# A change to a kernel

A Trainium2 kernel in Tile. Each change is traced through the code before it is run; then its result is given, and at the end why.

## The reference

~~~python
import jax, jax.numpy as jnp
from jax import lax
import numpy as np
D_MODEL = 2048
BATCH = 1
SEQ = 256
DEPTH = 1
N_MIXERS = 2
EXPAND = 2
BRANCH_WIDTH = EXPAND * D_MODEL
SC_WIDTH = 3
LRU_CONV_WIDTH = 4
LRU_HEAD_DIM = 256
LRU_HEADS = BRANCH_WIDTH // LRU_HEAD_DIM
RGLRU_C = 8.0
N_CONV_LAYERS = (DEPTH + 1) // N_MIXERS
N_LRU_LAYERS = DEPTH // N_MIXERS
EPS = 1e-6
kernel_name = "hybrid_shortconv_rglru_adaln"
def rmsnorm(x, g):
    xf = x.astype(jnp.float32)
    y = xf * lax.rsqrt(jnp.mean(xf * xf, axis=-1, keepdims=True) + EPS)
    return (y * g.astype(jnp.float32)).astype(x.dtype)
def adaln(h, c, w, b):
    mod = jnp.einsum('bd,df->bf', jax.nn.silu(c), w) + b
    shift, scale, gate = jnp.split(mod, 3, axis=-1)
    h = h * (1.0 + scale[:, None, :]) + shift[:, None, :]
    return h, gate
def causal_depthwise_conv(u, w):
    width, e = w.shape
    rhs = w[:, None, :].astype(u.dtype)
    return lax.conv_general_dilated(
        u, rhs, window_strides=(1,), padding=[(width - 1, 0)],
        dimension_numbers=('NWC', 'WIO', 'NWC'), feature_group_count=e)
def short_conv_mixer(h, w_in, conv_w, w_out):
    proj = jnp.einsum('bsd,de->bse', h, w_in)
    b_gate, c_gate, v, g = jnp.split(proj, 4, axis=-1)
    u = causal_depthwise_conv(c_gate * v, conv_w)
    y = b_gate * u * jax.nn.silu(g)
    return jnp.einsum('bse,ed->bsd', y, w_out)
def _linear_recurrence_combine(left, right):
    a_l, b_l = left
    a_r, b_r = right
    return a_l * a_r, a_r * b_l + b_r
def rglru_mixer(h, w_in, conv_w, conv_b, w_a, b_a, w_x, b_x, lam, w_out):
    proj = jnp.einsum('bsd,de->bse', h, w_in)
    v, g = jnp.split(proj, 2, axis=-1)
    v = causal_depthwise_conv(v, conv_w) + conv_b
    bsz, seq, e = v.shape
    n_heads, head_dim = w_a.shape[0], w_a.shape[1]
    vh = v.reshape(bsz, seq, n_heads, head_dim)
    r = jax.nn.sigmoid(jnp.einsum('bshi,hij->bshj', vh, w_a) + b_a).reshape(bsz, seq, e)
    i = jax.nn.sigmoid(jnp.einsum('bshi,hij->bshj', vh, w_x) + b_x).reshape(bsz, seq, e)
    log_a = -RGLRU_C * r.astype(jnp.float32) * jax.nn.softplus(-lam.astype(jnp.float32))
    a = jnp.exp(log_a)
    norm_mult = jnp.sqrt(-jnp.expm1(2.0 * log_a))
    b = norm_mult * (i * v).astype(jnp.float32)
    _, hs = lax.associative_scan(_linear_recurrence_combine, (a, b), axis=1)
    y = hs.astype(h.dtype) * jax.nn.silu(g)
    return jnp.einsum('bse,ed->bsd', y, w_out)
def setup_inputs(seed: int = 0) -> dict:
    key = jax.random.key(seed)
    ks = jax.random.split(key, 24)
    D, E, H, Dh = D_MODEL, BRANCH_WIDTH, LRU_HEADS, LRU_HEAD_DIM
    nA, nB = N_CONV_LAYERS, N_LRU_LAYERS
    f32 = jnp.float32
    n = lambda k, shape, s: jax.random.normal(k, shape, f32) * s
    x = jax.random.normal(ks[0], (BATCH, SEQ, D), f32)
    c = jax.random.normal(ks[1], (BATCH, D), f32)
    norm_g = 1.0 + n(ks[2], (DEPTH, D), 0.02)
    ada_w = n(ks[3], (DEPTH, D, 3 * D), 0.5 * D ** -0.5)
    ada_b = n(ks[4], (DEPTH, 3 * D), 0.02)
    sc_w_in = n(ks[5], (nA, D, 4 * E), D ** -0.5)
    sc_conv_w = n(ks[6], (nA, SC_WIDTH, E), SC_WIDTH ** -0.5)
    sc_w_out = n(ks[7], (nA, E, D), E ** -0.5)
    lru_w_in = n(ks[8], (nB, D, 2 * E), D ** -0.5)
    lru_conv_w = n(ks[9], (nB, LRU_CONV_WIDTH, E), LRU_CONV_WIDTH ** -0.5)
    lru_conv_b = n(ks[10], (nB, E), 0.02)
    lru_w_a = n(ks[11], (nB, H, Dh, Dh), Dh ** -0.5)
    lru_b_a = n(ks[12], (nB, H, Dh), 0.02)
    lru_w_x = n(ks[13], (nB, H, Dh, Dh), Dh ** -0.5)
    lru_b_x = n(ks[14], (nB, H, Dh), 0.02)
    a_pow_c = jax.random.uniform(ks[15], (nB, E), f32, minval=0.9, maxval=0.999)
    a0 = a_pow_c ** (1.0 / RGLRU_C)
    lru_lambda = jnp.log(a0) - jnp.log1p(-a0)
    lru_w_out = n(ks[16], (nB, E, D), E ** -0.5)
    final_g = 1.0 + n(ks[17], (D,), 0.02)
    return {
        "x": x, "c": c, "norm_g": norm_g, "ada_w": ada_w, "ada_b": ada_b,
        "sc_w_in": sc_w_in, "sc_conv_w": sc_conv_w, "sc_w_out": sc_w_out,
        "lru_w_in": lru_w_in, "lru_conv_w": lru_conv_w, "lru_conv_b": lru_conv_b,
        "lru_w_a": lru_w_a, "lru_b_a": lru_b_a, "lru_w_x": lru_w_x, "lru_b_x": lru_b_x,
        "lru_lambda": lru_lambda, "lru_w_out": lru_w_out, "final_g": final_g,
    }
def reference(x, c, norm_g, ada_w, ada_b, sc_w_in, sc_conv_w, sc_w_out,
              lru_w_in, lru_conv_w, lru_conv_b, lru_w_a, lru_b_a, lru_w_x, lru_b_x,
              lru_lambda, lru_w_out, final_g):
    for layer in range(DEPTH):
        j = layer // N_MIXERS
        h = rmsnorm(x, norm_g[layer])
        h, gate = adaln(h, c, ada_w[layer], ada_b[layer])
        if layer % N_MIXERS == 0:
            y = short_conv_mixer(h, sc_w_in[j], sc_conv_w[j], sc_w_out[j])
        else:
            y = rglru_mixer(h, lru_w_in[j], lru_conv_w[j], lru_conv_b[j],
                            lru_w_a[j], lru_b_a[j], lru_w_x[j], lru_b_x[j],
                            lru_lambda[j], lru_w_out[j])
        x = x + gate[:, None, :] * y
    return rmsnorm(x, final_g)
_drawn_inputs = setup_inputs
def setup_inputs(seed=0):
    import zlib
    import numpy as np
    out = dict(_drawn_inputs(seed))
    spreads = {}
    factors = {'norm_g': 5.944, 'ada_b': 2.767, 'final_g': 2.829}
    for name, (base, spread) in spreads.items():
        noise = np.random.default_rng([zlib.crc32(name.encode()), seed]).standard_normal(out[name].shape)
        drawn = base * np.exp(spread * noise) if base else spread * noise
        out[name] = __import__('jax').numpy.asarray(drawn.astype(out[name].dtype))
    for name, factor in factors.items():
        out[name] = (out[name] * factor).astype(out[name].dtype)
    return out
~~~

## The kernel

This version passes the check below.

~~~python
from contextlib import ExitStack
import concourse.bass as bass
import concourse.tile as tile
from concourse import mybir
from concourse._compat import with_exitstack
from concourse.masks import make_identity
F32 = mybir.dt.float32
F32R = mybir.dt.float32r
AF = mybir.ActivationFunctionType
ALU = mybir.AluOpType
P = 128
D = 2048
E = 4096
T = 256
KT = D // P
NCT = E // P
TT = T // P
EPS = 1e-6
NS = 12
HALF = 6
GROUPS = [2, 2, 3, 4, 5]
SLOT = 2048
@with_exitstack
def short_conv_layer(ctx: ExitStack, tc: tile.TileContext, x, c, norm_g, ada_w, ada_b, w_in, conv_w, w_out, final_g, out):
    nc = tc.nc
    PSUM = bass.MemoryType.PSUM
    const = ctx.enter_context(tc.tile_pool(name="const", bufs=1))
    wpool = ctx.enter_context(tc.tile_pool(name="wpool", bufs=3))
    psum = ctx.enter_context(tc.tile_pool(name="psum", bufs=6, space=PSUM))
    hpool = ctx.enter_context(tc.tile_pool(name="hpool", bufs=1, side="right"))
    rows1 = const.tile([80, P], F32, tag="rows1", name="rows1")
    rows2 = const.tile([96, P], F32, tag="rows2", name="rows2")
    nc.sync.dma_start(rows1[0:16, :], c.rearrange("o (k p) -> (o k) p", p=P))
    nc.sync.dma_start(rows1[16:32, :], norm_g.rearrange("o (k p) -> (o k) p", p=P))
    nc.sync.dma_start(rows1[32:80, :], ada_b.rearrange("o (k p) -> (o k) p", p=P))
    nc.sync.dma_start(rows2[:, :], conv_w.rearrange("w (k p) -> (w k) p", p=P))
    xt = []
    for t in range(TT):
        xx = wpool.tile([P, SLOT], F32, tag="raw", name=f"x{t}", bufs=5)
        nc.sync.dma_start(xx, x[t * P : (t + 1) * P, :])
        xt.append(xx)
    ident = const.tile([P, P], F32, tag="ident", name="ident")
    make_identity(nc, ident)
    ones = const.tile([P, P], F32, tag="ones", name="ones")
    nc.vector.memset(ones, 1.0)
    eps_t = const.tile([P, 1], F32, tag="eps", name="eps_t")
    nc.vector.memset(eps_t, EPS)
    ssq = const.tile([P, TT], F32, tag="ssq", name="ssq")
    rstd = const.tile([P, TT], F32, tag="rstd", name="rstd")
    for t in range(TT):
        junk = wpool.tile([P, SLOT], F32, tag="raw", name=f"junk{t}", bufs=5)
        nc.scalar.activation(junk, xt[t], AF.Square, accum_out=ssq[:, t : t + 1])
    nc.scalar.activation(rstd, ssq, AF.Sqrt, bias=eps_t, scale=1.0 / D)
    nc.vector.reciprocal(rstd, rstd)
    for t in range(TT):
        nc.vector.tensor_scalar_mul(xt[t], xt[t], rstd[:, t : t + 1])
    vec = const.tile([P, 80], F32, tag="vec", name="vec")
    cw = const.tile([P, 96], F32, tag="cw", name="cw")
    for rows, n, dst in ((rows1, 80, vec), (rows2, 96, cw)):
        tp = psum.tile([P, 512], F32, tag="sm", name="tp_v", bufs=2)
        nc.tensor.transpose(tp[:, :n], rows[:n, :], ident[:n, :n])
        nc.vector.tensor_copy(dst, tp[:, :n])
    sc_ = const.tile([P, KT], F32, tag="silu", name="silu_c")
    nc.scalar.activation(sc_, vec[:, 0:16], AF.Silu)
    gT = vec[:, 16:32]
    b_shift = vec[:, 32:48]
    b_scale = vec[:, 48:64]
    shift = const.tile([P, KT], F32, tag="shift", name="shift")
    scale = const.tile([P, KT], F32, tag="scale", name="scale")
    hT = hpool.tile([P, KT, 2 * T], F32R, tag="big", name="hT")
    n_split = [0]
    def split(raw, n, pool_share=0):
        hi = wpool.tile([P, SLOT], F32R, tag="hi", name="hi")
        lo = wpool.tile([P, SLOT], F32R, tag="lo", name="lo")
        n_split[0] += 1
        eng = nc.gpsimd if pool_share and n_split[0] % pool_share == 0 else nc.vector
        nc.scalar.copy(hi[:, :n], raw[:, :n])
        eng.tensor_tensor(out=lo[:, :n], in0=raw[:, :n], in1=hi[:, :n].bitcast(F32), op=ALU.subtract)
        return hi, lo
    def mm_in(dst, wh, wl, k, first, last, whole_first):
        hh = hT[:, k, 0:T]
        hl = hT[:, k, T : 2 * T]
        nc.tensor.matmul(dst, wh, hh, start=first and whole_first, stop=False, skip_group_check=True)
        nc.tensor.matmul(dst, wh, hl, start=False, stop=False, skip_group_check=True)
        nc.tensor.matmul(dst, wl, hh, start=False, stop=last, skip_group_check=True)
    def conv(ct, u, cv):
        nc.scalar.activation(u, cv, AF.Copy, scale=cw[:, 64 + ct : 65 + ct])
        nc.vector.scalar_tensor_tensor(
            out=u[:, 1:T], in0=cv[:, 0 : T - 1], scalar=cw[:, 32 + ct : 33 + ct], in1=u[:, 1:T], op0=ALU.mult, op1=ALU.add
        )
        nc.vector.scalar_tensor_tensor(
            out=u[:, 2:T], in0=cv[:, 0 : T - 2], scalar=cw[:, ct : ct + 1], in1=u[:, 2:T], op0=ALU.mult, op1=ALU.add
        )
    accp = tc.alloc_tile_pool(name="accp", bufs=1, side="right")
    acc = accp.tile([P, 4, NS, T], F32, tag="acc", name="acc")
    adap = tc.alloc_tile_pool(name="adap", bufs=2)
    k0 = 0
    for g, nk in enumerate(GROUPS):
        w = nk * P
        kk = {2: 8, 3: 4, 4: 4, 5: 2}[nk]
        gv = adap.tile([P, 2, 5 * P], F32, tag="gv", name="gv")
        for part in range(2):
            col = part * D + k0 * P
            for j in range(0, KT, kk):
                at = adap.tile([P, SLOT], F32, tag="at", name="at", bufs=3)
                at3 = at[:, : kk * w].rearrange("p (k f) -> p k f", k=kk)
                nc.sync.dma_start(at3, ada_w[0, j * P : (j + kk) * P, col : col + w].rearrange("(k p) f -> p k f", p=P))
                for i in range(kk):
                    s = sc_[:, j + i : j + i + 1]
                    if j + i == 0:
                        nc.vector.tensor_scalar_mul(gv[:, part, :w], at3[:, i, :], s)
                    else:
                        nc.vector.scalar_tensor_tensor(
                            out=gv[:, part, :w], in0=at3[:, i, :], scalar=s, in1=gv[:, part, :w], op0=ALU.mult, op1=ALU.add
                        )
        ps = psum.tile([P, 512], F32, tag="sm", name="ps_g", bufs=2)
        for part in range(2):
            for i in range(nk):
                j = part * nk + i
                nc.tensor.matmul(ps[:, j : j + 1], gv[:, part, i * P : (i + 1) * P], ones[:, 0:1], start=True, stop=True)
        ks = slice(k0, k0 + nk)
        nc.vector.tensor_tensor(out=shift[:, ks], in0=ps[:, 0:nk], in1=b_shift[:, ks], op=ALU.add)
        nc.vector.tensor_tensor(out=scale[:, ks], in0=ps[:, nk : 2 * nk], in1=b_scale[:, ks], op=ALU.add)
        nc.vector.scalar_tensor_tensor(
            out=scale[:, ks], in0=scale[:, ks], scalar=1.0, in1=gT[:, ks], op0=ALU.add, op1=ALU.mult
        )
        for k in range(k0, k0 + nk):
            tp = psum.tile([P, 512], F32, tag="sm", name="tp_h", bufs=2)
            for t in range(TT):
                nc.tensor.transpose(tp[:, t * P : (t + 1) * P], xt[t][:, k * P : (k + 1) * P], ident)
            hf = const.tile([P, T], F32, tag="hf", name="hf", bufs=2)
            nc.vector.tensor_scalar(
                out=hf, in0=tp[:, :T], scalar1=scale[:, k : k + 1], scalar2=shift[:, k : k + 1], op0=ALU.mult, op1=ALU.add
            )
            nc.scalar.copy(hT[:, k, 0:T], hf)
            nc.vector.tensor_tensor(out=hT[:, k, T : 2 * T], in0=hf, in1=hT[:, k, 0:T].bitcast(F32), op=ALU.subtract)
        for half in range(NS // HALF):
            for q in (1, 2, 3, 0):
                col = q * E + half * HALF * P
                banks = [psum.tile([P, 512], F32, tag="mm", name="mm_s") for _ in range(HALF // 2)]
                for s0 in range(0, nk, 2):
                    sk = min(2, nk - s0)
                    n = sk * HALF * P
                    raw = wpool.tile([P, SLOT], F32, tag="raw", name="raw", bufs=5)
                    r = (k0 + s0) * P
                    nc.sync.dma_start(
                        raw[:, :n].rearrange("p (k f) -> p k f", k=sk),
                        w_in[0, r : r + sk * P, col : col + HALF * P].rearrange("(k p) f -> p k f", p=P),
                    )
                    hi, lo = split(raw, n, 3)
                    for i in range(sk):
                        for m in range(HALF):
                            o = (i * HALF + m) * P
                            dst = banks[m // 2][:, (m % 2) * T : (m % 2 + 1) * T]
                            mm_in(dst, hi[:, o : o + P], lo[:, o : o + P], k0 + s0 + i, s0 + i == 0, s0 + i == nk - 1, m % 2 == 0)
                for b in range(HALF // 2):
                    a = acc[:, q, half * HALF + 2 * b : half * HALF + 2 * b + 2, :].rearrange("p a t -> p (a t)")
                    if g == 0:
                        nc.scalar.copy(a, banks[b])
                    else:
                        nc.vector.tensor_tensor(out=a, in0=banks[b], in1=a, op=ALU.add)
        k0 += nk
    adap.release()
    ysp = ctx.enter_context(tc.tile_pool(name="ysp", bufs=1))
    ys = ysp.tile([P, NS, 2, T], F32R, tag="ys", name="ys")
    for ct in range(0, NS, 2):
        cq, vq, gq, bq = (acc[:, q, ct : ct + 2, :] for q in (1, 2, 3, 0))
        nc.gpsimd.tensor_tensor(out=cq, in0=cq, in1=vq, op=ALU.mult)
        nc.scalar.activation(gq, gq, AF.Silu)
        for j in range(2):
            conv(ct + j, vq[:, j, :], cq[:, j, :])
        nc.gpsimd.tensor_tensor(out=gq, in0=gq, in1=bq, op=ALU.mult)
        nc.vector.tensor_tensor(out=vq, in0=vq, in1=gq, op=ALU.mult)
        nc.scalar.copy(ys[:, ct : ct + 2, 0, :], vq)
        nc.vector.tensor_tensor(
            out=ys[:, ct : ct + 2, 1, :], in0=vq, in1=ys[:, ct : ct + 2, 0, :].bitcast(F32), op=ALU.subtract
        )
    accp.release()
    yrp = ctx.enter_context(tc.tile_pool(name="yrp", bufs=1, side="right"))
    tmp = ctx.enter_context(tc.tile_pool(name="tmp", bufs=1))
    yr = yrp.tile([P, NCT - NS, 2, T], F32R, tag="yr", name="yr")
    gate = yrp.tile([P, D], F32, tag="gate", name="gate")
    nc.sync.dma_start(gate, ada_b[0:1, 2 * D : 3 * D].partition_broadcast(P))
    gate_todo = [(dc, j) for dc in range(4) for j in range(0, KT, 4)]
    gacc = [None]
    def gate_piece():
        if not gate_todo:
            return
        dc, j = gate_todo.pop(0)
        at = wpool.tile([P, SLOT], F32, tag="raw", name="at_g", bufs=5)
        at3 = at.rearrange("p (k f) -> p k f", k=4)
        col = 2 * D + dc * 512
        nc.sync.dma_start(at3, ada_w[0, j * P : (j + 4) * P, col : col + 512].rearrange("(k p) f -> p k f", p=P))
        if j == 0:
            gacc[0] = tmp.tile([P, 512], F32, tag="gacc", name="gacc")
        ga = gacc[0]
        for i in range(4):
            s = sc_[:, j + i : j + i + 1]
            if j + i == 0:
                nc.vector.tensor_scalar_mul(ga, at3[:, i, :], s)
            else:
                nc.vector.scalar_tensor_tensor(out=ga, in0=at3[:, i, :], scalar=s, in1=ga, op0=ALU.mult, op1=ALU.add)
        if j + 4 == KT:
            ps = psum.tile([P, 512], F32, tag="sm", name="ps_gate", bufs=2)
            nc.tensor.matmul(ps, ones, ga, start=True, stop=True)
            gd = gate[:, dc * 512 : (dc + 1) * 512]
            nc.vector.tensor_tensor(out=gd, in0=ps, in1=gd, op=ALU.add)
    KP = 8
    n_piece = 0
    for ct in range(NS, NCT, 2):
        got = {}
        for q in (1, 2, 3, 0):
            bank = psum.tile([P, 512], F32, tag="mm", name="mm_b")
            col = q * E + ct * P
            for kp in range(0, KT, KP):
                raw = wpool.tile([P, SLOT], F32, tag="raw", name="raw", bufs=5)
                nc.sync.dma_start(
                    raw.rearrange("p (k f) -> p k f", k=KP),
                    w_in[0, kp * P : (kp + KP) * P, col : col + 2 * P].rearrange("(k p) f -> p k f", p=P),
                )
                hi, lo = split(raw, SLOT)
                for m in range(2):
                    for i in range(KP):
                        o = (i * 2 + m) * P
                        mm_in(bank[:, m * T : (m + 1) * T], hi[:, o : o + P], lo[:, o : o + P], kp + i, kp + i == 0, kp + i == KT - 1, m == 0)
                n_piece += 1
                if n_piece % 4 == 2:
                    gate_piece()
            if q == 1:
                cv = tmp.tile([P, 2 * T], F32, tag="cv", name="cv", bufs=2)
                nc.scalar.copy(cv, bank)
            elif q == 2:
                nc.vector.tensor_tensor(out=cv, in0=bank, in1=cv, op=ALU.mult)
                u = tmp.tile([P, 2, T], F32, tag="u", name="u")
                for j in range(2):
                    conv(ct + j, u[:, j, :], cv[:, j * T : (j + 1) * T])
            elif q == 3:
                sg = tmp.tile([P, 2, T], F32, tag="sg", name="sg")
                nc.scalar.activation(sg, bank.rearrange("p (a t) -> p a t", a=2), AF.Silu)
                nc.gpsimd.tensor_tensor(out=u, in0=u, in1=sg, op=ALU.mult)
            else:
                y0 = ct - NS
                nc.vector.tensor_tensor(out=u, in0=bank.rearrange("p (a t) -> p a t", a=2), in1=u, op=ALU.mult)
                nc.scalar.copy(yr[:, y0 : y0 + 2, 0, :], u)
                nc.vector.tensor_tensor(
                    out=yr[:, y0 : y0 + 2, 1, :], in0=u, in1=yr[:, y0 : y0 + 2, 0, :].bitcast(F32), op=ALU.subtract
                )
    while gate_todo:
        gate_piece()
    big = hpool.tile([P, 4, D], F32, tag="big", name="big")
    fg = big[:, 2, :]
    for t in range(TT):
        nc.sync.dma_start(big[:, t, :], x[t * P : (t + 1) * P, :])
    nc.sync.dma_start(fg, final_g.rearrange("(o d) -> o d", o=1).partition_broadcast(P))
    fsq = const.tile([P, TT, 4], F32, tag="fsq", name="fsq")
    EP = 4
    for dc in range(4):
        dcs = slice(dc * 512, (dc + 1) * 512)
        po = [psum.tile([P, 512], F32, tag="mm", name="mm_o") for _ in range(TT)]
        for ep in range(0, NCT, EP):
            raw = wpool.tile([P, SLOT], F32, tag="raw", name="raw", bufs=5)
            nc.sync.dma_start(
                raw.rearrange("p (k f) -> p k f", k=EP),
                w_out[0, ep * P : (ep + EP) * P, dcs].rearrange("(k p) f -> p k f", p=P),
            )
            hi, lo = split(raw, SLOT)
            for t in range(TT):
                for i in range(EP):
                    ct = ep + i
                    y = ys[:, ct] if ct < NS else yr[:, ct - NS]
                    yh = y[:, 0, t * P : (t + 1) * P]
                    yl = y[:, 1, t * P : (t + 1) * P]
                    o = slice(i * 512, (i + 1) * 512)
                    nc.tensor.matmul(po[t], yh, hi[:, o], start=ct == 0, stop=False)
                    nc.tensor.matmul(po[t], yh, lo[:, o], start=False, stop=False)
                    nc.tensor.matmul(po[t], yl, hi[:, o], start=False, stop=ct == NCT - 1)
        for t in range(TT):
            r = big[:, t, dcs]
            pr = big[:, 3, (dc % 2) * 1024 + t * 512 : (dc % 2) * 1024 + (t + 1) * 512]
            nc.vector.tensor_tensor(out=pr, in0=po[t], in1=gate[:, dcs], op=ALU.mult)
            nc.vector.tensor_tensor(out=r, in0=r, in1=pr, op=ALU.add)
            nc.scalar.activation(pr, r, AF.Square, accum_out=fsq[:, t, dc : dc + 1])
    for t in range(TT):
        fs = const.tile([P, 1], F32, tag="fs", name="fs", bufs=2)
        nc.vector.reduce_sum(fs, fsq[:, t, :], axis=mybir.AxisListType.X)
        nc.scalar.activation(fs, fs, AF.Sqrt, bias=eps_t, scale=1.0 / D)
        nc.vector.reciprocal(fs, fs)
        for dh in range(2):
            dd = slice(dh * 1024, (dh + 1) * 1024)
            nc.vector.scalar_tensor_tensor(
                out=big[:, t, dd], in0=big[:, t, dd], scalar=fs, in1=fg[:, dd], op0=ALU.mult, op1=ALU.mult
            )
            nc.sync.dma_start(out[t * P : (t + 1) * P, dd], big[:, t, dd])
_INS = ["x", "c", "norm_g", "ada_w", "ada_b", "sc_w_in", "sc_conv_w", "sc_w_out", "final_g"]
def kernel(**inputs):
    import numpy as _np
    import concourse.bacc as _bacc
    from concourse.bass_utils import run_bass_kernel_spmd as _run
    nc = _bacc.Bacc("TRN2", target_bir_lowering=False, num_devices=1)
    arrays, args = {}, []
    for name in _INS:
        a = _np.ascontiguousarray(inputs[name])
        if name in ("x", "sc_conv_w"):
            a = a.reshape(a.shape[1:])
        arrays[f"in_{name}_dram"] = a
        args.append(nc.dram_tensor(f"in_{name}_dram", a.shape, mybir.dt.from_np(a.dtype), kind="ExternalInput").ap())
    args.append(nc.dram_tensor("out_0_dram", (T, D), F32, kind="ExternalOutput").ap())
    with tile.TileContext(nc) as tc:
        short_conv_layer(tc, *args)
    r = _run(nc, [arrays], core_ids=[0])
    return r.results[0]["out_0_dram"].reshape(1, T, D)
~~~

## The check

Each version is built for the chip and then run in the instruction-level simulator with its race detector on. The run must end, and the outputs must be finite and agree with the reference within bounds. A version can fail by a data race, a semaphore race, a deadlock, NaN or inf, wrong values, a read of memory that it has not written, or a refusal by the build. The simulator fills memory that was never written with NaN and refuses most reads of bytes that still belong to an earlier tile. Tile gives a tile its slot at its first write; tiles of one tag take their slots in the order in which the code first writes them, while other ready work may be reordered; a deadlock over slots is found when the kernel is built. The race detector takes semaphore waits and drains, with what follows from them, as order. Queue order serves between TensorE's matmuls and transposes, except in the row-tile case below; on another engine it does not order a compute instruction's write after an earlier compute instruction's read, whatever the distance. It also counts as data races, when nothing orders them, two engines on one PSUM bank and 32-partition quadrant, reads included; two matmuls from different row tiles of one tiling mode into one bank and quadrant; and two Pool instructions in which different Q7 cores both read or both write the same 16 partitions, the cores being counted from each operand's start partition. A wait on an engine's compute instruction covers its earlier compute instructions. Most reads of SBUF or PSUM bytes last written under another tensor's name are refused, padding included.

## Change 1, to the kernel above

~~~diff
--- before.py
+++ after.py
@@ -16,10 +16,39 @@
 NCT = E // P
 TT = T // P
 EPS = 1e-6
-NS = 12
-HALF = 6
-GROUPS = [2, 2, 3, 4, 5]
+CHUNKS = [6, 5, 5]
+NS = sum(CHUNKS)
+ADA = [1, 1, 2, 2, 2, 2, 2, 2, 2]
 SLOT = 2048
+ASLOT = 1024
+QUARTERS = (1, 2, 3, 0)
+def plan():
+    rate = 0.34e6
+    steps, done, ready = [], {}, []
+    load, pe, group = 8.0, 0.0, 0
+    parts = [(ch, q) for ch in range(len(CHUNKS)) for q in QUARTERS]
+    def ada():
+        nonlocal load, group
+        steps.append(("ada", group))
+        load += ADA[group] * 2 * D * P * 4 / rate + 0.3
+        ready.extend([load + 4.0] * ADA[group])
+        group += 1
+    ada()
+    while any(done.get(p, 0) < KT for p in parts):
+        for p in parts:
+            lo = done.get(p, 0)
+            if lo == KT:
+                continue
+            while group < len(ADA) and (len(ready) <= lo or load + ADA[group] * 2 * D * P * 4 / rate < pe - 4.0):
+                ada()
+            pe = max(pe, ready[lo])
+            hi = sum(r <= pe for r in ready)
+            n = (hi - lo) * CHUNKS[p[0]]
+            steps.append(("mm", *p, lo, hi))
+            done[p] = hi
+            load += n * P * P * 4 / rate
+            pe = max(pe, load + 3.0 - n * 0.2) + n * 0.328
+    return steps
 @with_exitstack
 def short_conv_layer(ctx: ExitStack, tc: tile.TileContext, x, c, norm_g, ada_w, ada_b, w_in, conv_w, w_out, final_g, out):
     nc = tc.nc
@@ -28,61 +57,76 @@
     wpool = ctx.enter_context(tc.tile_pool(name="wpool", bufs=3))
     psum = ctx.enter_context(tc.tile_pool(name="psum", bufs=6, space=PSUM))
     hpool = ctx.enter_context(tc.tile_pool(name="hpool", bufs=1, side="right"))
+    def raw_tile(name):
+        return wpool.tile([P, SLOT], F32, tag="raw", name=name, bufs=3)
     rows1 = const.tile([80, P], F32, tag="rows1", name="rows1")
     rows2 = const.tile([96, P], F32, tag="rows2", name="rows2")
     nc.sync.dma_start(rows1[0:16, :], c.rearrange("o (k p) -> (o k) p", p=P))
+    xt = [raw_tile(f"x{t}") for t in range(TT)]
+    for t in range(TT):
+        for dh in range(2):
+            dd = slice(dh * (D // 2), (dh + 1) * (D // 2))
+            nc.sync.dma_start(xt[t][:, dd], x[t * P : (t + 1) * P, dd])
     nc.sync.dma_start(rows1[16:32, :], norm_g.rearrange("o (k p) -> (o k) p", p=P))
     nc.sync.dma_start(rows1[32:80, :], ada_b.rearrange("o (k p) -> (o k) p", p=P))
-    nc.sync.dma_start(rows2[:, :], conv_w.rearrange("w (k p) -> (w k) p", p=P))
-    xt = []
-    for t in range(TT):
-        xx = wpool.tile([P, SLOT], F32, tag="raw", name=f"x{t}", bufs=5)
-        nc.sync.dma_start(xx, x[t * P : (t + 1) * P, :])
-        xt.append(xx)
     ident = const.tile([P, P], F32, tag="ident", name="ident")
     make_identity(nc, ident)
     ones = const.tile([P, P], F32, tag="ones", name="ones")
     nc.vector.memset(ones, 1.0)
     eps_t = const.tile([P, 1], F32, tag="eps", name="eps_t")
     nc.vector.memset(eps_t, EPS)
-    ssq = const.tile([P, TT], F32, tag="ssq", name="ssq")
+    ssq = const.tile([P, 2, TT], F32, tag="ssq", name="ssq")
     rstd = const.tile([P, TT], F32, tag="rstd", name="rstd")
+    junk = wpool.tile([P, SLOT], F32, tag="hi", name="junk")
     for t in range(TT):
-        junk = wpool.tile([P, SLOT], F32, tag="raw", name=f"junk{t}", bufs=5)
-        nc.scalar.activation(junk, xt[t], AF.Square, accum_out=ssq[:, t : t + 1])
-    nc.scalar.activation(rstd, ssq, AF.Sqrt, bias=eps_t, scale=1.0 / D)
+        for dh in range(2):
+            dd = slice(dh * (D // 2), (dh + 1) * (D // 2))
+            nc.scalar.activation(junk[:, dd], xt[t][:, dd], AF.Square, accum_out=ssq[:, dh, t : t + 1])
+    nc.vector.tensor_tensor(out=rstd, in0=ssq[:, 0, :], in1=ssq[:, 1, :], op=ALU.add)
+    nc.scalar.activation(rstd, rstd, AF.Sqrt, bias=eps_t, scale=1.0 / D)
     nc.vector.reciprocal(rstd, rstd)
-    for t in range(TT):
-        nc.vector.tensor_scalar_mul(xt[t], xt[t], rstd[:, t : t + 1])
+    for dh in range(2):
+        dd = slice(dh * (D // 2), (dh + 1) * (D // 2))
+        for t in range(TT):
+            nc.vector.tensor_scalar_mul(xt[t][:, dd], xt[t][:, dd], rstd[:, t : t + 1])
+    hT = hpool.tile([P, KT, 2 * T], F32R, tag="big", name="hT")
+    hh_ = hT[:, :, 0:T]
+    hl_ = hT[:, :, T : 2 * T]
+    x0 = const.tile([P, T], F32, tag="x0", name="x0")
     vec = const.tile([P, 80], F32, tag="vec", name="vec")
     cw = const.tile([P, 96], F32, tag="cw", name="cw")
-    for rows, n, dst in ((rows1, 80, vec), (rows2, 96, cw)):
+    silu_c = const.tile([P, KT], F32, tag="silu", name="silu_c")
+    def turn(rows, n, lo, dst):
         tp = psum.tile([P, 512], F32, tag="sm", name="tp_v", bufs=2)
-        nc.tensor.transpose(tp[:, :n], rows[:n, :], ident[:n, :n])
-        nc.vector.tensor_copy(dst, tp[:, :n])
-    sc_ = const.tile([P, KT], F32, tag="silu", name="silu_c")
-    nc.scalar.activation(sc_, vec[:, 0:16], AF.Silu)
+        nc.tensor.transpose(tp[:, : n - lo], rows[lo:n, :], ident[lo:n, lo:n])
+        nc.vector.tensor_copy(dst, tp[:, : n - lo])
+    turn(rows1, 16, 0, vec[:, 0:16])
+    nc.scalar.activation(silu_c, vec[:, 0:16], AF.Silu)
+    for k in range(0, KT, 2):
+        tp = psum.tile([P, 2, T], F32, tag="sm", name="tp_x", bufs=2)
+        for i in range(2):
+            for t in range(TT):
+                nc.tensor.transpose(tp[:, i, t * P : (t + 1) * P], xt[t][:, (k + i) * P : (k + i + 1) * P], ident)
+        if k == 0:
+            nc.scalar.copy(x0, tp[:, 0, :])
+        nc.scalar.copy(hh_[:, k : k + 2, :], tp)
+        nc.vector.tensor_tensor(
+            out=hl_[:, k : k + 2, :], in0=tp, in1=hh_[:, k : k + 2, :].bitcast(F32), op=ALU.subtract
+        )
+    turn(rows1, 80, 0, vec)
     gT = vec[:, 16:32]
     b_shift = vec[:, 32:48]
     b_scale = vec[:, 48:64]
+    nc.sync.dma_start(rows2[:, :], conv_w.rearrange("w (k p) -> (w k) p", p=P))
+    turn(rows2, 96, 0, cw)
     shift = const.tile([P, KT], F32, tag="shift", name="shift")
     scale = const.tile([P, KT], F32, tag="scale", name="scale")
-    hT = hpool.tile([P, KT, 2 * T], F32R, tag="big", name="hT")
-    n_split = [0]
-    def split(raw, n, pool_share=0):
+    def split(raw, n):
         hi = wpool.tile([P, SLOT], F32R, tag="hi", name="hi")
         lo = wpool.tile([P, SLOT], F32R, tag="lo", name="lo")
-        n_split[0] += 1
-        eng = nc.gpsimd if pool_share and n_split[0] % pool_share == 0 else nc.vector
         nc.scalar.copy(hi[:, :n], raw[:, :n])
-        eng.tensor_tensor(out=lo[:, :n], in0=raw[:, :n], in1=hi[:, :n].bitcast(F32), op=ALU.subtract)
+        nc.vector.tensor_tensor(out=lo[:, :n], in0=raw[:, :n], in1=hi[:, :n].bitcast(F32), op=ALU.subtract)
         return hi, lo
-    def mm_in(dst, wh, wl, k, first, last, whole_first):
-        hh = hT[:, k, 0:T]
-        hl = hT[:, k, T : 2 * T]
-        nc.tensor.matmul(dst, wh, hh, start=first and whole_first, stop=False, skip_group_check=True)
-        nc.tensor.matmul(dst, wh, hl, start=False, stop=False, skip_group_check=True)
-        nc.tensor.matmul(dst, wl, hh, start=False, stop=last, skip_group_check=True)
     def conv(ct, u, cv):
         nc.scalar.activation(u, cv, AF.Copy, scale=cw[:, 64 + ct : 65 + ct])
         nc.vector.scalar_tensor_tensor(
@@ -91,90 +135,112 @@
         nc.vector.scalar_tensor_tensor(
             out=u[:, 2:T], in0=cv[:, 0 : T - 2], scalar=cw[:, ct : ct + 1], in1=u[:, 2:T], op0=ALU.mult, op1=ALU.add
         )
+    def split_y(dst, y):
+        nc.scalar.copy(dst[:, :, 0, :], y)
+        nc.vector.tensor_tensor(out=dst[:, :, 1, :], in0=y, in1=dst[:, :, 0, :].bitcast(F32), op=ALU.subtract)
     accp = tc.alloc_tile_pool(name="accp", bufs=1, side="right")
     acc = accp.tile([P, 4, NS, T], F32, tag="acc", name="acc")
     adap = tc.alloc_tile_pool(name="adap", bufs=2)
-    k0 = 0
-    for g, nk in enumerate(GROUPS):
+    adas = ada_w[0].rearrange("(k p) (s f) -> p k s f", p=P, s=3)
+    def ada_group(k0, nk):
         w = nk * P
-        kk = {2: 8, 3: 4, 4: 4, 5: 2}[nk]
-        gv = adap.tile([P, 2, 5 * P], F32, tag="gv", name="gv")
-        for part in range(2):
-            col = part * D + k0 * P
-            for j in range(0, KT, kk):
-                at = adap.tile([P, SLOT], F32, tag="at", name="at", bufs=3)
-                at3 = at[:, : kk * w].rearrange("p (k f) -> p k f", k=kk)
-                nc.sync.dma_start(at3, ada_w[0, j * P : (j + kk) * P, col : col + w].rearrange("(k p) f -> p k f", p=P))
-                for i in range(kk):
-                    s = sc_[:, j + i : j + i + 1]
-                    if j + i == 0:
-                        nc.vector.tensor_scalar_mul(gv[:, part, :w], at3[:, i, :], s)
-                    else:
-                        nc.vector.scalar_tensor_tensor(
-                            out=gv[:, part, :w], in0=at3[:, i, :], scalar=s, in1=gv[:, part, :w], op0=ALU.mult, op1=ALU.add
-                        )
+        kk = ASLOT // (2 * w)
+        gv = adap.tile([P, 2, 2 * P], F32, tag="gv", name="gv")
+        g2 = gv[:, :, :w]
+        for j in range(0, KT, kk):
+            at = adap.tile([P, ASLOT], F32, tag="at", name="at", bufs=4)
+            at4 = at.rearrange("p (k s f) -> p k s f", k=kk, s=2)
+            for s in range(2):
+                nc.sync.dma_start(at4[:, :, s, :], adas[:, j : j + kk, s, k0 * P : k0 * P + w])
+            for i in range(kk):
+                s = silu_c[:, j + i : j + i + 1]
+                if j + i == 0:
+                    nc.vector.tensor_scalar_mul(g2, at4[:, i], s)
+                else:
+                    nc.vector.scalar_tensor_tensor(out=g2, in0=at4[:, i], scalar=s, in1=g2, op0=ALU.mult, op1=ALU.add)
         ps = psum.tile([P, 512], F32, tag="sm", name="ps_g", bufs=2)
-        for part in range(2):
+        for s in range(2):
             for i in range(nk):
-                j = part * nk + i
-                nc.tensor.matmul(ps[:, j : j + 1], gv[:, part, i * P : (i + 1) * P], ones[:, 0:1], start=True, stop=True)
+                j = s * nk + i
+                nc.tensor.matmul(ps[:, j : j + 1], gv[:, s, i * P : (i + 1) * P], ones[:, 0:1], start=True, stop=True)
         ks = slice(k0, k0 + nk)
+        nc.vector.tensor_tensor(out=scale[:, ks], in0=ps[:, nk : 2 * nk], in1=b_scale[:, ks], op=ALU.add)
         nc.vector.tensor_tensor(out=shift[:, ks], in0=ps[:, 0:nk], in1=b_shift[:, ks], op=ALU.add)
-        nc.vector.tensor_tensor(out=scale[:, ks], in0=ps[:, nk : 2 * nk], in1=b_scale[:, ks], op=ALU.add)
         nc.vector.scalar_tensor_tensor(
             out=scale[:, ks], in0=scale[:, ks], scalar=1.0, in1=gT[:, ks], op0=ALU.add, op1=ALU.mult
         )
         for k in range(k0, k0 + nk):
-            tp = psum.tile([P, 512], F32, tag="sm", name="tp_h", bufs=2)
-            for t in range(TT):
-                nc.tensor.transpose(tp[:, t * P : (t + 1) * P], xt[t][:, k * P : (k + 1) * P], ident)
-            hf = const.tile([P, T], F32, tag="hf", name="hf", bufs=2)
-            nc.vector.tensor_scalar(
-                out=hf, in0=tp[:, :T], scalar1=scale[:, k : k + 1], scalar2=shift[:, k : k + 1], op0=ALU.mult, op1=ALU.add
+            if k == 0:
+                hf = x0
+            else:
+                hf = const.tile([P, T], F32, tag="hf", name="hf", bufs=2)
+                nc.vector.tensor_tensor(out=hf, in0=hh_[:, k].bitcast(F32), in1=hl_[:, k].bitcast(F32), op=ALU.add)
+            nc.scalar.activation(hf, hf, AF.Identity, bias=shift[:, k : k + 1], scale=scale[:, k : k + 1])
+            nc.scalar.copy(hh_[:, k], hf)
+            nc.vector.tensor_tensor(out=hl_[:, k], in0=hf, in1=hh_[:, k].bitcast(F32), op=ALU.subtract)
+    after = mybir.DependencyInfo(mybir.DependencyClass.NoSync, mybir.DependencyReason.DATA)
+    def part(ch, q, k0, k1):
+        n_ct = CHUNKS[ch]
+        ct0 = sum(CHUNKS[:ch])
+        col = q * E + ct0 * P
+        nb = (n_ct + 1) // 2
+        banks = [psum.tile([P, 512], F32, tag="mm", name="mm_s") for _ in range(nb)]
+        step = SLOT // (n_ct * P)
+        for s0 in range(k0, k1, step):
+            sk = min(step, k1 - s0)
+            n = sk * n_ct * P
+            raw = raw_tile("raw_s")
+            nc.sync.dma_start(
+                raw[:, :n].rearrange("p (k f) -> p k f", k=sk),
+                w_in[0, s0 * P : (s0 + sk) * P, col : col + n_ct * P].rearrange("(k p) f -> p k f", p=P),
             )
-            nc.scalar.copy(hT[:, k, 0:T], hf)
-            nc.vector.tensor_tensor(out=hT[:, k, T : 2 * T], in0=hf, in1=hT[:, k, 0:T].bitcast(F32), op=ALU.subtract)
-        for half in range(NS // HALF):
-            for q in (1, 2, 3, 0):
-                col = q * E + half * HALF * P
-                banks = [psum.tile([P, 512], F32, tag="mm", name="mm_s") for _ in range(HALF // 2)]
-                for s0 in range(0, nk, 2):
-                    sk = min(2, nk - s0)
-                    n = sk * HALF * P
-                    raw = wpool.tile([P, SLOT], F32, tag="raw", name="raw", bufs=5)
-                    r = (k0 + s0) * P
-                    nc.sync.dma_start(
-                        raw[:, :n].rearrange("p (k f) -> p k f", k=sk),
-                        w_in[0, r : r + sk * P, col : col + HALF * P].rearrange("(k p) f -> p k f", p=P),
-                    )
-                    hi, lo = split(raw, n, 3)
-                    for i in range(sk):
-                        for m in range(HALF):
-                            o = (i * HALF + m) * P
-                            dst = banks[m // 2][:, (m % 2) * T : (m % 2 + 1) * T]
-                            mm_in(dst, hi[:, o : o + P], lo[:, o : o + P], k0 + s0 + i, s0 + i == 0, s0 + i == nk - 1, m % 2 == 0)
-                for b in range(HALF // 2):
-                    a = acc[:, q, half * HALF + 2 * b : half * HALF + 2 * b + 2, :].rearrange("p a t -> p (a t)")
-                    if g == 0:
-                        nc.scalar.copy(a, banks[b])
-                    else:
-                        nc.vector.tensor_tensor(out=a, in0=banks[b], in1=a, op=ALU.add)
-        k0 += nk
-    adap.release()
-    ysp = ctx.enter_context(tc.tile_pool(name="ysp", bufs=1))
-    ys = ysp.tile([P, NS, 2, T], F32R, tag="ys", name="ys")
-    for ct in range(0, NS, 2):
-        cq, vq, gq, bq = (acc[:, q, ct : ct + 2, :] for q in (1, 2, 3, 0))
-        nc.gpsimd.tensor_tensor(out=cq, in0=cq, in1=vq, op=ALU.mult)
+            hi, lo = split(raw, n)
+            for i in range(sk):
+                k = s0 + i
+                hh, hl = hh_[:, k], hl_[:, k]
+                for m in range(n_ct):
+                    o = slice((i * n_ct + m) * P, (i * n_ct + m + 1) * P)
+                    dst = banks[m // 2][:, (m % 2) * T : (m % 2 + 1) * T]
+                    first = nc.tensor.matmul(dst, hi[:, o], hh, start=k == k0 and m % 2 == 0, stop=False, skip_group_check=True)
+                    if k == k0 and m % 2 == 0:
+                        opener = first
+                    elif k == k0:
+                        tc.add_manual_dep(first.ins, opener.ins.name, after, reason="the bank's flags are cleared first")
+                    nc.tensor.matmul(dst, hi[:, o], hl, start=False, stop=False, skip_group_check=True)
+                    nc.tensor.matmul(dst, lo[:, o], hh, start=False, stop=k == k1 - 1, skip_group_check=True)
+        for b in range(nb):
+            nm = min(2, n_ct - 2 * b)
+            a = acc[:, q, ct0 + 2 * b : ct0 + 2 * b + nm, :].rearrange("p a t -> p (a t)")
+            if k0 == 0:
+                nc.scalar.copy(a, banks[b][:, : nm * T])
+            else:
+                nc.vector.tensor_tensor(out=a, in0=banks[b][:, : nm * T], in1=a, op=ALU.add)
+    def mixed(ct, n):
+        cq, vq, gq, bq = (acc[:, q, ct : ct + n, :] for q in QUARTERS)
+        nc.vector.tensor_tensor(out=cq, in0=cq, in1=vq, op=ALU.mult)
         nc.scalar.activation(gq, gq, AF.Silu)
-        for j in range(2):
+        for j in range(n):
             conv(ct + j, vq[:, j, :], cq[:, j, :])
-        nc.gpsimd.tensor_tensor(out=gq, in0=gq, in1=bq, op=ALU.mult)
+        nc.vector.tensor_tensor(out=gq, in0=gq, in1=bq, op=ALU.mult)
         nc.vector.tensor_tensor(out=vq, in0=vq, in1=gq, op=ALU.mult)
-        nc.scalar.copy(ys[:, ct : ct + 2, 0, :], vq)
-        nc.vector.tensor_tensor(
-            out=ys[:, ct : ct + 2, 1, :], in0=vq, in1=ys[:, ct : ct + 2, 0, :].bitcast(F32), op=ALU.subtract
-        )
+        split_y(ys[:, ct : ct + n], vq)
+    groups_left = len(ADA)
+    ys = None
+    for step in plan():
+        if step[0] == "ada":
+            g = step[1]
+            ada_group(sum(ADA[:g]), ADA[g])
+            if g == len(ADA) - 1:
+                adap.release()
+                ysp = ctx.enter_context(tc.tile_pool(name="ysp", bufs=1))
+                ys = ysp.tile([P, NS, 2, T], F32R, tag="ys", name="ys")
+        else:
+            _, ch, q, k0, k1 = step
+            part(ch, q, k0, k1)
+            if q == QUARTERS[-1] and k1 == KT:
+                ct0 = sum(CHUNKS[:ch])
+                for ct in range(0, CHUNKS[ch], 2):
+                    mixed(ct0 + ct, min(2, CHUNKS[ch] - ct))
     accp.release()
     yrp = ctx.enter_context(tc.tile_pool(name="yrp", bufs=1, side="right"))
     tmp = ctx.enter_context(tc.tile_pool(name="tmp", bufs=1))
@@ -187,15 +253,14 @@
         if not gate_todo:
             return
         dc, j = gate_todo.pop(0)
-        at = wpool.tile([P, SLOT], F32, tag="raw", name="at_g", bufs=5)
+        at = raw_tile("at_g")
         at3 = at.rearrange("p (k f) -> p k f", k=4)
-        col = 2 * D + dc * 512
-        nc.sync.dma_start(at3, ada_w[0, j * P : (j + 4) * P, col : col + 512].rearrange("(k p) f -> p k f", p=P))
+        nc.sync.dma_start(at3, adas[:, j : j + 4, 2, dc * 512 : (dc + 1) * 512])
         if j == 0:
             gacc[0] = tmp.tile([P, 512], F32, tag="gacc", name="gacc")
         ga = gacc[0]
         for i in range(4):
-            s = sc_[:, j + i : j + i + 1]
+            s = silu_c[:, j + i : j + i + 1]
             if j + i == 0:
                 nc.vector.tensor_scalar_mul(ga, at3[:, i, :], s)
             else:
@@ -208,12 +273,11 @@
     KP = 8
     n_piece = 0
     for ct in range(NS, NCT, 2):
-        got = {}
-        for q in (1, 2, 3, 0):
-            bank = psum.tile([P, 512], F32, tag="mm", name="mm_b")
+        for q in QUARTERS:
+            banks = [psum.tile([P, 2, T], F32, tag="mm", name="mm_b") for _ in range(2)]
             col = q * E + ct * P
             for kp in range(0, KT, KP):
-                raw = wpool.tile([P, SLOT], F32, tag="raw", name="raw", bufs=5)
+                raw = raw_tile("raw")
                 nc.sync.dma_start(
                     raw.rearrange("p (k f) -> p k f", k=KP),
                     w_in[0, kp * P : (kp + KP) * P, col : col + 2 * P].rearrange("(k p) f -> p k f", p=P),
@@ -221,30 +285,32 @@
                 hi, lo = split(raw, SLOT)
                 for m in range(2):
                     for i in range(KP):
-                        o = (i * 2 + m) * P
-                        mm_in(bank[:, m * T : (m + 1) * T], hi[:, o : o + P], lo[:, o : o + P], kp + i, kp + i == 0, kp + i == KT - 1, m == 0)
+                        k = kp + i
+                        o = slice((i * 2 + m) * P, (i * 2 + m + 1) * P)
+                        nc.tensor.matmul(
+                            banks[m].rearrange("p a t -> p (a t)"), hi[:, o], hT[:, k, :], start=k == 0, stop=False, skip_group_check=True
+                        )
+                        nc.tensor.matmul(banks[m][:, 0, :], lo[:, o], hh_[:, k], start=False, stop=k == KT - 1, skip_group_check=True)
                 n_piece += 1
                 if n_piece % 4 == 2:
                     gate_piece()
+            z = tmp.tile([P, 2, T], F32, tag=f"z{q}", name=f"z{q}", bufs=1)
+            for m in range(2):
+                nc.scalar.copy(z[:, m, :], banks[m][:, 1, :])
+                nc.vector.tensor_tensor(out=z[:, m, :], in0=banks[m][:, 0, :], in1=z[:, m, :], op=ALU.add)
             if q == 1:
-                cv = tmp.tile([P, 2 * T], F32, tag="cv", name="cv", bufs=2)
-                nc.scalar.copy(cv, bank)
+                zc = z
             elif q == 2:
-                nc.vector.tensor_tensor(out=cv, in0=bank, in1=cv, op=ALU.mult)
-                u = tmp.tile([P, 2, T], F32, tag="u", name="u")
+                nc.vector.tensor_tensor(out=zc, in0=z, in1=zc, op=ALU.mult)
                 for j in range(2):
-                    conv(ct + j, u[:, j, :], cv[:, j * T : (j + 1) * T])
+                    conv(ct + j, z[:, j, :], zc[:, j, :])
+                u = z
             elif q == 3:
-                sg = tmp.tile([P, 2, T], F32, tag="sg", name="sg")
-                nc.scalar.activation(sg, bank.rearrange("p (a t) -> p a t", a=2), AF.Silu)
-                nc.gpsimd.tensor_tensor(out=u, in0=u, in1=sg, op=ALU.mult)
-            else:
-                y0 = ct - NS
-                nc.vector.tensor_tensor(out=u, in0=bank.rearrange("p (a t) -> p a t", a=2), in1=u, op=ALU.mult)
-                nc.scalar.copy(yr[:, y0 : y0 + 2, 0, :], u)
-                nc.vector.tensor_tensor(
-                    out=yr[:, y0 : y0 + 2, 1, :], in0=u, in1=yr[:, y0 : y0 + 2, 0, :].bitcast(F32), op=ALU.subtract
-                )
+                nc.scalar.activation(z, z, AF.Silu)
+                nc.vector.tensor_tensor(out=u, in0=u, in1=z, op=ALU.mult)
+            else:
+                nc.vector.tensor_tensor(out=u, in0=z, in1=u, op=ALU.mult)
+                split_y(yr[:, ct - NS : ct - NS + 2], u)
     while gate_todo:
         gate_piece()
     big = hpool.tile([P, 4, D], F32, tag="big", name="big")
@@ -254,43 +320,60 @@
     nc.sync.dma_start(fg, final_g.rearrange("(o d) -> o d", o=1).partition_broadcast(P))
     fsq = const.tile([P, TT, 4], F32, tag="fsq", name="fsq")
     EP = 4
-    for dc in range(4):
-        dcs = slice(dc * 512, (dc + 1) * 512)
-        po = [psum.tile([P, 512], F32, tag="mm", name="mm_o") for _ in range(TT)]
-        for ep in range(0, NCT, EP):
-            raw = wpool.tile([P, SLOT], F32, tag="raw", name="raw", bufs=5)
-            nc.sync.dma_start(
-                raw.rearrange("p (k f) -> p k f", k=EP),
-                w_out[0, ep * P : (ep + EP) * P, dcs].rearrange("(k p) f -> p k f", p=P),
-            )
-            hi, lo = split(raw, SLOT)
-            for t in range(TT):
-                for i in range(EP):
-                    ct = ep + i
-                    y = ys[:, ct] if ct < NS else yr[:, ct - NS]
-                    yh = y[:, 0, t * P : (t + 1) * P]
-                    yl = y[:, 1, t * P : (t + 1) * P]
-                    o = slice(i * 512, (i + 1) * 512)
-                    nc.tensor.matmul(po[t], yh, hi[:, o], start=ct == 0, stop=False)
-                    nc.tensor.matmul(po[t], yh, lo[:, o], start=False, stop=False)
-                    nc.tensor.matmul(po[t], yl, hi[:, o], start=False, stop=ct == NCT - 1)
-        for t in range(TT):
-            r = big[:, t, dcs]
-            pr = big[:, 3, (dc % 2) * 1024 + t * 512 : (dc % 2) * 1024 + (t + 1) * 512]
-            nc.vector.tensor_tensor(out=pr, in0=po[t], in1=gate[:, dcs], op=ALU.mult)
-            nc.vector.tensor_tensor(out=r, in0=r, in1=pr, op=ALU.add)
-            nc.scalar.activation(pr, r, AF.Square, accum_out=fsq[:, t, dc : dc + 1])
-    for t in range(TT):
+    LATE = 3
+    def out_mm(po, t, ep, hi, lo):
+        for i in range(EP):
+            ct = ep * EP + i
+            y = ys[:, ct] if ct < NS else yr[:, ct - NS]
+            yh = y[:, 0, t * P : (t + 1) * P]
+            yl = y[:, 1, t * P : (t + 1) * P]
+            o = slice(i * 512, (i + 1) * 512)
+            nc.tensor.matmul(po, yh, hi[:, o], start=ct == 0, stop=False)
+            nc.tensor.matmul(po, yh, lo[:, o], start=False, stop=False)
+            nc.tensor.matmul(po, yl, hi[:, o], start=False, stop=ct == NCT - 1)
+    def finish(t):
         fs = const.tile([P, 1], F32, tag="fs", name="fs", bufs=2)
         nc.vector.reduce_sum(fs, fsq[:, t, :], axis=mybir.AxisListType.X)
         nc.scalar.activation(fs, fs, AF.Sqrt, bias=eps_t, scale=1.0 / D)
         nc.vector.reciprocal(fs, fs)
         for dh in range(2):
             dd = slice(dh * 1024, (dh + 1) * 1024)
-            nc.vector.scalar_tensor_tensor(
-                out=big[:, t, dd], in0=big[:, t, dd], scalar=fs, in1=fg[:, dd], op0=ALU.mult, op1=ALU.mult
+            if dh == 0:
+                nc.scalar.activation(big[:, t, dd], big[:, t, dd], AF.Copy, scale=fs)
+            else:
+                nc.vector.tensor_scalar_mul(big[:, t, dd], big[:, t, dd], fs)
+            nc.sync.dma_start(out[t * P : (t + 1) * P, dd], big[:, t, dd])
+    for dc in range(4):
+        dcs = slice(dc * 512, (dc + 1) * 512)
+        po = [psum.tile([P, 512], F32, tag="mm", name="mm_o") for _ in range(TT)]
+        n_ep = NCT // EP
+        late = []
+        for ep in range(n_ep):
+            raw = raw_tile("raw_o")
+            nc.sync.dma_start(
+                raw.rearrange("p (k f) -> p k f", k=EP),
+                w_out[0, ep * EP * P : (ep + 1) * EP * P, dcs].rearrange("(k p) f -> p k f", p=P),
             )
-            nc.sync.dma_start(out[t * P : (t + 1) * P, dd], big[:, t, dd])
+            hi, lo = split(raw, SLOT)
+            out_mm(po[0], 0, ep, hi, lo)
+            if dc == 3 and ep >= n_ep - LATE:
+                late.append((ep, hi, lo))
+            else:
+                out_mm(po[1], 1, ep, hi, lo)
+        def gated(t):
+            r = big[:, t, dcs]
+            pr = big[:, 3, (dc % 2) * 1024 + t * 512 : (dc % 2) * 1024 + (t + 1) * 512]
+            nc.vector.tensor_tensor(out=pr, in0=po[t], in1=gate[:, dcs], op=ALU.mult)
+            nc.vector.tensor_tensor(out=r, in0=r, in1=pr, op=ALU.add)
+            nc.scalar.activation(pr, r, AF.Square, accum_out=fsq[:, t, dc : dc + 1])
+            nc.vector.tensor_tensor(out=r, in0=r, in1=fg[:, dcs], op=ALU.mult)
+        gated(0)
+        if dc == 3:
+            finish(0)
+        for ep, hi, lo in late:
+            out_mm(po[1], 1, ep, hi, lo)
+        gated(1)
+    finish(1)
 _INS = ["x", "c", "norm_g", "ada_w", "ada_b", "sc_w_in", "sc_conv_w", "sc_w_out", "final_g"]
 def kernel(**inputs):
     import numpy as _np
~~~

### Trace

1. The hunks in order.
- Constants: `CHUNKS = [6, 5, 5]`, so `NS` = 16; `ADA` sums to 16; `plan()` orders the `ada_group` and `part` calls.
- Prologue: tag `raw` drops to 3 slots; `junk` joins tag `hi`; `ssq` is split by halves of D; `x` is transposed early into `hT`; new `x0` and `turn`; `split` loses GpSimd.
- `ada_group`, `part`, `mixed`, `split_y`: `at` [P,1024] with 4 slots, `gv`, `mm` banks, a manual edge, `acc` [P,4,16,256], `ys`.
- Gate: source becomes `adas[..., 2, ...]`.
- Main loop: two `mm` banks per quarter, tags `z0`..`z3`.
- Output: `out_mm`, `gated`, `finish`, `LATE = 3`.

2. Does SBUF hold? Bytes per partition, phase one: `wpool` has `raw`, `hi`, `lo` at 3×8192 each = 73728; `hT` 16×512×4 = 32768; `acc` 4×16×256×4 = 65536; `adap` has `gv` 2×2048 + `at` 4×4096 = 20480. Sum 192512.
After `adap.release()`, `ys` (16×2×256×4 = 32768) replaces it: 204800.
`const`, each tag generously rounded up to 128 bytes: `rows1`, `rows2`, `ident`, `ones` 2048; `x0` 1024; `hf` 2048; `vec`, `cw` 768; `eps`, `ssq`, `rstd`, `silu`, `shift`, `scale`, `fsq` 896; `fs` 256. Total at most 7040, peak at most 211840.
The Trainium skill, "SBUF — State Buffer", gives about 208 KiB usable, leaving about 1,000 bytes on this count. Scratch inside `make_identity` is not printed.
Last phase: 73728 + 32768 + `ys` 32768 + `yr` 32768 + `gate` 8192 + `tmp` 5×2048 + 7040 = 197504.
PSUM: `mm` 6 + `sm` 2 = 8 banks; each new [P,2,256] fp32 tile is 2 KiB.

3. Slots in the prologue. `xt` holds two of three `raw` slots. Its last readers are the `tp_x` transposes, which need only `rstd`, `ident` and `sm` slots, so both free without waiting on a weight load. `junk` frees after four Squares. No cycle forms.

4. Values in the prologue. `ssq[:, dh, t]` gets all four columns by `accum_out` before the add into `rstd`. The first `turn(rows1, 16, 0, ...)` reads `rows1[0:16]`, written by the first DMA. The second rewrites `vec[:, 0:16]` with the same values after the Silu read, a tracked write after read.
In the `tp_x` loop, for k = 0, 2, …, 14, four transposes fill `tp`. ScalarE writes `hh_`, then VectorE reads `tp` as its one PSUM input and `hh_`; that data dependence separates the two engines on the bank. `x0` is a ScalarE copy preceding it on the same engine, covered by the same wait. All 16 k of both halves are written.

5. `ada_group`. nk = 1: w = 128, kk = 4, `at4` is 4×2×128 = 1024. nk = 2: w = 256, kk = 2, again 1024. Both `s` DMAs fill the tile; dim 0 is the partition on both sides. `s` = 0, 1 are shift and scale as in `jnp.split`, columns from `k0 * P`. `ps` column `s * nk + i` matches `ps[:, 0:nk]` and `ps[:, nk : 2 * nk]`; the matmuls are single-shot, so cleared bits lose nothing.
`hf = hh + hl` rebuilds normalised x up to the rounding of the low part; Identity with pointer `scale` and `bias` gives `x*scale + shift`. Each k is rebuilt once, since groups start at 0, 1, 2, 4, …, 14.

6. `plan()` by hand. One unit of ada costs 6.17, one weight tile 0.193. `ada()` 0: load 14.47, `ready` = [18.47].
Part (0,1): lo 0, pe 18.47, hi 1, n 6, load 15.63, pe 20.44. Part (0,2): 21.79 < 16.44 is false; pe ends 22.41. pe gains about 0.14 per tile on load, and a prefetch needs pe − load > 10.17: after (2,3), load 25.8 and pe 37.8, so group 1 is issued before (2,0), ready 36.3, and that part takes k 0..2.
`hi` counts entries of `ready`, and `pe >= ready[lo]` with `ready` ascending, so lo < hi ≤ the k already traced through `ada_group`. No matmul reads an unmodulated `hT[:, k]`, and each part's ranges tile 0..16.
Is `ys` None in `mixed`? `k1 == KT` needs 16 ready entries, hence group 8 traced, where `ys` is made.

7. Can `mixed` run before a quarter is complete? It fires on q = 0 reaching 16. In step 6, q = 0 ran ahead of its siblings once, so the last round matters. If group 8 became ready between (ch,3) and (ch,0), q = 0 would end at 16 with siblings at 14 or lower. Continuing the recurrence:
- Round 2: (2,0) ends load 34.2, pe 41.1. All take lo 1, hi 2; the gap reaches about 14 against the needed 16.3. (2,0) has lo 2 and forces group 2: load 57.1, ready 61.1, k 2..4, load 59.0, pe 64.4.
- Round 3: others 2..4, gap +0.27 per column tile: 16.3 is passed after (1,0) (gap 17.3, load 76.0, pe 93.3). Group 3: load 88.6, ready 92.6; chunk 2 takes 2..6, (2,0) 4..6; ends load 102.1, pe 116.2.
- Round 4: (0,1) 4..6, (0,2) 4..6 bring gap 17.3 (load 106.7, pe 124.1). Group 4: load 119.4, ready 123.4; (0,3), (0,0) take 4..8, gap 11.2 (128.6, 139.8); (1,1), (1,2) gap 16.6 (136.3, 152.9). Group 5: 149.0, ready 153.0, just after pe; (1,3) 4..8, (1,0) 4..10, gap 10.7 (158.6, 169.3); (2,1) 6..10, (2,2), gap 16.1; (2,3) gap 18.8 (170.2, 189.0). Group 6: 182.8, ready 186.8; (2,0) 6..12 ends (188.6, 198.9).
- Round 5: (0,1) 6..12 (195.5, 210.7); (0,2) (202.5, 222.5). Group 7: 215.1, ready 219.1; (0,3) 8..14 (222.1, 234.3); (0,0) 8..14 (229.0, 246.1). Group 8: 241.6, ready 245.6 ≤ 246.1.
So (1,1) onward reach 16 in order, chunks 1 and 2 complete q 1, 2, 3 then 0; round 6 does the same for chunk 0. Even if (1,1) missed by the 0.5 margin, it would stop at 14 while (1,0) reached 16, so that margin decides. Rounding in the hand sums is about 0.1 to 0.3.

8. `part` flags. `start` is set only on even m at `k0`; it clears the bank, the odd half then overwrites on clear bits, and the manual edge keeps the opener first. The Trainium skill, "PSUM — Partial Sum Buffer", lists this idiom for disjoint columns. For n_ct = 5, step = 3, n ≤ 1920; bank 2 is read only over `nm * T` = 256. `k0 == 0` copies, later ranges add.

9. Main loop. The 512-wide matmul at k = 0 starts the whole bank; `lo`×`hh_` adds on the first half; `z` sums both. `zc`, `u` use separate tags; `conv` writes `z2` after its read, tracked. ct = 16..30 gives 8×8 = 64 pieces, 16 gate pieces.

10. Late tiles. ep 5, 6, 7 hold exactly three `hi` and three `lo` slots; none waits for another. `fsq` takes squares before `r *= fg`; `finish(0)` follows `gated(0)` at dc 3 and applies `fs` alone, which matches the reference.

11. No certain fault appeared. The riskiest access is `mixed` reading `acc`, closed by `q == QUARTERS[-1] and k1 == KT` with group 8 ready before (1,1); next comes the SBUF margin of about 1,000 bytes. The forecast is a pass.

Verdict before the run: it passes the check (chance of passing: 66 in 100).

### Result

The version gave wrong values.

~~~text
output 0 (1, 256, 2048): relative error 2.215e-01 (under 2e-2 is asked for); farthest at (0, 144, 1279): -4.355027198791504 for -14.756002426147461
~~~

## Trying a fix

The message gives a relative error of 2.215e-01 against 2e-2, farthest at (0, 144, 1279). `mixed` runs when q = 0 reaches `KT`, but `plan()` can issue an `ada` between siblings. Step 6 is wrong: after (2,1), pe 34.54 minus load 23.91 exceeds 10.17, so group 1 precedes (2,2). Continued, group 7 precedes (2,0) and group 8 precedes (0,3). Thus (0,1) and (0,2) take 8..14, but (0,3) and (0,0) take 8..16. `if q == QUARTERS[-1] and k1 == KT` then mixes chunk 0 without k 14 and 15 of c_gate and v; round 6 adds them after `ys` is written. The repair counts finished quarters per chunk. Changing the trigger preserves the planned order, whatever quarter ends last.

~~~diff
--- before.py
+++ after.py
@@ -225,5 +225,5 @@
         nc.vector.tensor_tensor(out=vq, in0=vq, in1=gq, op=ALU.mult)
         split_y(ys[:, ct : ct + n], vq)
-    groups_left = len(ADA)
+    full = [0] * len(CHUNKS)
     ys = None
     for step in plan():
@@ -238,5 +238,6 @@
             _, ch, q, k0, k1 = step
             part(ch, q, k0, k1)
-            if q == QUARTERS[-1] and k1 == KT:
+            full[ch] += k1 == KT
+            if full[ch] == len(QUARTERS):
                 ct0 = sum(CHUNKS[:ch])
                 for ct in range(0, CHUNKS[ch], 2):
~~~

Each quarter reaches `KT` once, so the count becomes four exactly at a chunk's last `part`; `mixed` then reads complete sums and runs once. Chunk 0 moves behind (0,2) in round 6, still after group 8 makes `ys` and before `accp.release()`. No tile or space is added. A second numerical fault behind the first remains possible, but the other printed arithmetic matches the reference, and the failing build already fitted, so a pass is likely. Chance of passing: 92 in 100.

The patched version passed the check.

The run confirms that counting finished quarters restores the values and that no second fault stops the patched version; it was not run on a chip. The patch cures the fault, since `mixed` now waits for all four sums of its chunk. It gives up only chunk 0's early `mixed`, now traced after those of chunks 1 and 2. The code shows another place: `plan()` could compute `hi` once for the four quarters of a chunk. Issuing groups only between chunks would not ensure equal ranges, since `hi` also grows as `pe` passes a later entry of `ready`.

## Why change 1 failed

A consumer of several sums may be traced only after the last addition to each of them. The rule comes from the code: `hi` counts `ready` at each part's own moment, so siblings can end at different k. The original kernel mixed only after the whole `GROUPS` loop. The order is fixed when the Python code is traced, so a run on a chip would leave out the same terms.

The trace in hindsight. Step 7 asked the right question and answered it from a wrong recurrence. Step 6's own figures show the slip: its gap after (2,3) is 12.0, against a threshold of 10.17, and a five-tile part adds only about 0.68, so the threshold was crossed two parts earlier. The `while` test was not worked out for those parts.

All rounds of step 7 inherit the shift. Recounted, groups 2 to 8 come before (2,2), (1,3), (0,1), (1,1), (2,1), (2,0) and (0,3). So step 7's "round 6 does the same for chunk 0" is false, and so is step 11's statement that the read of `acc` is closed by the trigger.

Chunks 1 and 2 do reach 16 in order in round 5, but the 0.5 margin at (1,1) decides nothing, because group 8 is already issued before (0,3). The case that step 7 set out to exclude, group 8 ready "between (ch,3) and (ch,0)", is only part of the danger; any point after (ch,1) and up to (ch,0) suffices. The tight SBUF margin that step 11 ranked next did no harm: the patched version has the same allocation and passed.

To carry over. When a planner gives sibling parts their own ranges and a consumer fires on the last sibling in loop order finishing, check that the trigger tests all siblings. Where it does not, evaluate the planner's threshold before every single part, since one missed crossing shifts all later rounds.
